# A change to a kernel

A Trainium2 kernel in Tile. Each change is traced through the code before it is run; then its result is given, and at the end why.

## The inputs

From the reference program:

~~~python
D_MODEL = 1024
BATCH = 1
SEQ = 512
DEPTH = 2
D_MIX = D_MODEL
FOX_HEADS = 8
FOX_HEAD_DIM = 64
FOX_WIDTH = FOX_HEADS * FOX_HEAD_DIM
Q_BLOCK = 128
S5_WIDTH = D_MIX - FOX_WIDTH
S5_GROUP = 16
S5_GROUPS = S5_WIDTH // S5_GROUP
S5_STATE = 64
EVEN_IN = 3 * FOX_WIDTH + FOX_HEADS + S5_WIDTH
MLSTM_HEADS = 8
MLSTM_HEAD_DIM = D_MIX // MLSTM_HEADS
MLSTM_CHUNK = 64
CONV_WIDTH = 4
ODD_IN = 4 * D_MIX + 2 * MLSTM_HEADS
N_GROUPS = 4
EXPERTS_PER_GROUP = 4
N_EXPERTS = N_GROUPS * EXPERTS_PER_GROUP
EXPERT_TOP_K = 2
D_EXPERT = 256
DN_ALPHA = (2 * DEPTH) ** 0.25
DN_BETA = (8 * DEPTH) ** -0.25
N_EVEN = (DEPTH + 1) // 2
N_ODD = DEPTH // 2
LN_EPS = 1e-5
kernel_name = 'fox_s5_mlstm_hmoe_deepnorm_trunk'
~~~

The reference program's inputs, by name, type and shape:

~~~text
x: float32 [1, 512, 1024]
ln_g: float32 [2, 2, 1024]
ln_b: float32 [2, 2, 1024]
even_w_in: float32 [1, 1024, 2056]
fox_f_bias: float32 [1, 8]
s5_a_re: float32 [1, 32, 64]
s5_a_im: float32 [1, 32, 64]
s5_log_dt: float32 [1, 32]
s5_b_re: float32 [1, 32, 64, 16]
s5_b_im: float32 [1, 32, 64, 16]
s5_c_re: float32 [1, 32, 16, 64]
s5_c_im: float32 [1, 32, 16, 64]
s5_d: float32 [1, 32, 16]
s5_w_glu: float32 [1, 512, 512]
s5_b_glu: float32 [1, 512]
even_w_out: float32 [1, 1024, 1024]
odd_w_in: float32 [1, 1024, 4112]
mlstm_conv_w: float32 [1, 4, 2048]
mlstm_conv_b: float32 [1, 2048]
mlstm_i_bias: float32 [1, 8]
mlstm_f_bias: float32 [1, 8]
odd_w_out: float32 [1, 1024, 1024]
moe_w_group: float32 [2, 1024, 4]
moe_b_group: float32 [2, 4]
moe_w_expert: float32 [2, 4, 1024, 4]
moe_b_expert: float32 [2, 4, 4]
moe_w_gate: float32 [2, 16, 1024, 256]
moe_w_up: float32 [2, 16, 1024, 256]
moe_w_down: float32 [2, 16, 256, 1024]
~~~

## The kernel

This version passes the check below. Parts that the changes do not touch are left out, as marked.

~~~python
from contextlib import ExitStack
import numpy as np
import concourse.bass as bass
import concourse.tile as tile
from concourse import mybir
from concourse.masks import make_identity
F32 = mybir.dt.float32
F32R = mybir.dt.float32r
BF16 = mybir.dt.bfloat16
I32 = mybir.dt.int32
AF = mybir.ActivationFunctionType
ALU = mybir.AluOpType
AX = mybir.AxisListType
PSUM = bass.MemoryType.PSUM
DRAM = bass.MemoryType.DRAM
ALPHA = 4.0 ** 0.25
EPS = 1e-5
MAGIC = 12582912.0
LOG2E = 1.4426950408889634
TWO_PI = 6.283185307179586
S5_AT = 1, 1, 2
QK_AT = 1, 3
NLAST = 2
def _f(x):
    return float(np.float32(x))
def _parts(value, bits):
    out = []
    rest = value
    for b in bits[:-1]:
        m = np.floor(np.log2(abs(rest)))
        q = 2.0 ** (b - 1 - m)
        p = np.round(rest * q) / q
        out.append(float(p))
        rest -= p
    out.append(_f(rest))
    return out
LN2_P = _parts(0.6931471805599453, (12, 24))
PI2_P = _parts(TWO_PI, (9, 9, 24))
class Trunk:
    def __init__(self, ctx, tc, I, out, dbg=None, stop=None):
        self.tc, self.nc, self.I, self.out = tc, tc.nc, I, out
        self.dbg = dbg or {}
        self.stop = stop
        self.piece_i = 0
# ... lines 45 to 47 left out
        def pool(name, bufs=1, **kw):
            return ctx.enter_context(tc.tile_pool(name=name, bufs=bufs, **kw))
        self.cp = pool("const")
        self.sp = pool("data")
        self.ps = pool("psum", space=PSUM)
        self.dr = pool("dram", space=DRAM)
        self.consts()
    BUFS = {"raw": 1, "raw2": 1, "wh": 2, "wl": 2, "x8": 4, "ca": 2, "s2": 9, "a": 9,
            "t": 5, "pt": 8, "xr": 4}
    def t(self, tag, shape, dtype=F32):
        self.n += 1
        return self.sp.tile(shape, dtype, tag=tag, bufs=self.BUFS[tag], name=f"{tag}_{self.n}")
    def sm(self, tag, shape, dtype=F32, bufs=2):
        self.n += 1
        return self.sp.tile(shape, dtype, tag=tag, bufs=bufs, name=f"{tag}_{self.n}")
    def p(self, tag, shape, dtype=F32):
        self.n += 1
        return self.ps.tile(shape, dtype, tag=tag, bufs=2,
                            name=f"{tag}_{self.n}")
    def D(self, name, ap):
        if name in self.dbg:
            self.nc.sync.dma_start(self.dbg[name], ap)
    def consts(self):
        nc, cp, I = self.nc, self.cp, self.I
        self.s5prm = cp.tile([128, 3, 32], F32, name="s5prm")
        nc.gpsimd.dma_start(self.s5prm, I["s5p"])
        self.ident = cp.tile([128, 128], F32, name="ident")
        make_identity(nc, self.ident)
        self.identb = cp.tile([128, 128], BF16, name="identb")
        nc.vector.tensor_copy(self.identb, self.ident)
        mf = self.t("t", [128, 128])
        nc.gpsimd.memset(mf, 0.0)
        nc.gpsimd.affine_select(mf, mf, pattern=[[-1, 128]], compare_op=ALU.is_ge,
                                fill=-1e30, base=0, channel_multiplier=1)
        self.maskqk = cp.tile([128, 128], BF16, name="maskqk")
        nc.vector.tensor_copy(self.maskqk, mf)
        mg = self.t("t", [128, 128])
        nc.gpsimd.memset(mg, 0.0)
        nc.gpsimd.affine_select(mg, mg, pattern=[[1, 128]], compare_op=ALU.is_ge,
                                fill=-1e30, base=0, channel_multiplier=-1)
        self.maskjt = cp.tile([128, 128], BF16, name="maskjt")
        nc.vector.tensor_copy(self.maskjt, mg)
# ... lines 90 to 93 left out
        self.tri = cp.tile([128, 128], BF16, name="tri")
        nc.vector.tensor_copy(self.tri, tr)
        self.onesb = cp.tile([128, 128], BF16, name="onesb")
# ... lines 97 to 103 left out
        self.sel = cp.tile([128, 2, 8], F32R, name="sel")
        nc.vector.tensor_copy(self.sel, sl)
        self.onesr = cp.tile([128, 1], F32R, name="onesr")
        nc.vector.tensor_copy(self.onesr, self.onesb[:, 0:1])
        self.ones = cp.tile([128, 1], F32, name="ones")
        nc.gpsimd.memset(self.ones, 1.0)
        self.nhalf = cp.tile([128, 1], F32, name="nhalf")
        nc.gpsimd.memset(self.nhalf, -0.5)
        self.sgn2 = cp.tile([128, 1], F32, name="sgn2")
        nc.gpsimd.memset(self.sgn2[0:64], 1.0)
        nc.gpsimd.memset(self.sgn2[64:128], -1.0)
        self.low = cp.tile([128, 5, 4, 4], BF16, name="low")
# ... lines 116 to 118 left out
        self.eoff = cp.tile([128, 16], F32, name="eoff")
        nc.gpsimd.iota(self.eoff, pattern=[[1, 16]], base=0, channel_multiplier=0,
                       allow_small_or_imprecise_dtypes=True)
        self.rover = cp.tile([128, 4], F32, name="rover")
        nc.gpsimd.iota(self.rover, pattern=[[128, 4]], base=2048, channel_multiplier=1,
                       allow_small_or_imprecise_dtypes=True)
        self.rgap = cp.tile([128, 4], F32, name="rgap")
        nc.vector.tensor_scalar(self.rgap, self.rover, -1.0, 2560.0, op0=ALU.mult, op1=ALU.add)
        self.iota1 = cp.tile([128, 128], F32, name="iota1")
        nc.gpsimd.iota(self.iota1, pattern=[[1, 128]], base=1, channel_multiplier=0,
                       allow_small_or_imprecise_dtypes=True)
        self.yd = self.dr.tile([2561, 1024], F32, name="yd")
        self.yo = [self.dr.tile([6145, 512], F32, name=f"yo{i}") for i in range(2)]
        self.cd = self.dr.tile([8192, 16], F32, name="cd")
        self.co = self.dr.tile([8192, 16], F32, name="co")
        self.xr = [None] * 4
    def router_consts(self):
        nc, cp = self.nc, self.cp
        rw = self.t("t", [128, 2, 8, 20])
        nc.gpsimd.dma_start(rw, self.I["rw"].rearrange("p l (k j) -> p l k j", k=8))
# ... lines 139 to 142 left out
        self.rw = cp.tile([128, 2, 8, 20], F32, name="rw")
        self.rs = cp.tile([128, 2, 20], F32, name="rs")
        self.rb = cp.tile([128, 2, 20], F32, name="rb")
# ... lines 146 to 152 left out
        ps = self.p("sm", [128, 2, 2, 20])
# ... lines 154 to 157 left out
    def zero_rows(self, i):
# ... lines 159 to 167 left out
        nc.sync.dma_start(own[:, 2 * i:2 * i + 2, :], z[:, None, :].to_broadcast([128, 2, 512]))
        last = self.yd[0:2048, :].rearrange("(p e) (h d) -> p (e h) d", p=128, h=2)[:, 32 - 2 * NLAST:, :]
        if i < NLAST:
            nc.sync.dma_start(last[:, 2 * i:2 * i + 2, :], z[:, None, :].to_broadcast([128, 2, 512]))
    def split(self, h, l, src, scale=None, eng=None):
        nc = self.nc
        if scale is None:
            a = nc.scalar.copy(h, src)
            b = (eng or nc.vector).tensor_sub(l, src, h.bitcast(F32))
            return a, b
        else:
            nc.scalar.activation(h, src, AF.Copy, scale=scale)
            nc.vector.scalar_tensor_tensor(l, src, scale, h.bitcast(F32),
                                           op0=ALU.mult, op1=ALU.subtract)
    def prefetch(self, shape, *a, **kw):
        self.ahead.append(self.load_piece(shape, *a, fresh=True, **kw))
    def load_piece(self, shape, htag="wh", ltag="wl", rtag="raw", eng=None, fresh=False, chunks=None, at=None, deps=None):
        nc = self.nc
        if self.ahead and not fresh:
            return self.ahead.pop(0)
        src = self.I["w"][self.piece_i if at is None else at]
        self.piece_i += at is None
        if rtag == "a":
            n = shape[1] // 2
            raws = [self.t("a", [128, 1024]) for _ in range(2)]
            for i, raw in enumerate(raws):
                nc.sync.dma_start(raw, src[:, i * 1024:(i + 1) * 1024])
            h = self.t(htag, shape, F32R)
            l = self.t(ltag, shape, F32R)
            for i, raw in enumerate(raws):
                cs = np.s_[:, i * n:(i + 1) * n, :]
                self.split(h[cs], l[cs], raw.rearrange("p (a b) -> p a b", a=n), eng=eng)
            return h, l
        raw = self.t(rtag, [128, 2048])
        h = self.t(htag, shape, F32R)
        l = self.t(ltag, shape, F32R)
        rv = raw.rearrange("p (a b) -> p a b", a=shape[1])
        if chunks is None:
            nc.sync.dma_start(raw, src)
            for ins, d in zip(self.split(h, l, rv, eng=eng), deps or ()):
                self.after(ins, [d])
        else:
            sv = src.rearrange("p (a b) -> p a b", a=shape[1])
            n = shape[1] // 4
            for c in range(4):
                cs = np.s_[:, c * n:(c + 1) * n, :]
                nc.sync.dma_start(rv[cs], sv[cs])
                chunks(c)
                self.split(h[cs], l[cs], rv[cs])
        return h, l
    def mm3(self, ps, a, b, first, last, ai, bi):
        nc = self.nc
        aH, aL = a
        bH, bL = b
        nc.tensor.matmul(ps, lhsT=aH[ai], rhs=bH[bi], start=first, stop=False)
        nc.tensor.matmul(ps, lhsT=aH[ai], rhs=bL[bi], start=False, stop=False)
        nc.tensor.matmul(ps, lhsT=aL[ai], rhs=bH[bi], start=False, stop=last)
    def load_ln(self, i):
        nc = self.nc
        g = self.t("a", [128, 1024])
        nc.sync.dma_start(g, self.I["ln"][2 * i:2 * i + 1, :].to_broadcast([128, 1024]))
        b = self.t("a", [128, 1024])
        nc.sync.dma_start(b, self.I["ln"][2 * i + 1:2 * i + 2, :].to_broadcast([128, 1024]))
        return g, b
    def rstd(self, ve):
        rs = self.sm("lnrs", [128, 1])
        self.last_pow = self.nc.gpsimd.tensor_tensor(rs, ve, self.nhalf, op=ALU.pow)
        return rs
    def ln_stats(self, y):
        V = self.nc.vector
        st = self.sm("lnst", [128, 2, 6])
        for i in range(2):
            V.bn_stats(st[:, i, :], y[:, i * 512:(i + 1) * 512])
        mv = self.sm("lnmv", [128, 2])
        V.bn_aggr(mv, st)
        ve = self.sm("lnve", [128, 1])
        V.tensor_scalar(ve, mv[:, 1:2], EPS, None, op0=ALU.add)
        return mv[:, 0:1], self.rstd(ve)
    def ln_apply(self, y, gb, mu, rs):
        V = self.nc.vector
        g, b = gb
        V.scalar_tensor_tensor(y, y, mu, g, op0=ALU.subtract, op1=ALU.mult)
        V.scalar_tensor_tensor(y, y, rs, b, op0=ALU.mult, op1=ALU.add)
    def ln_sums(self, y, s, gb):
        nc = self.nc
        V = nc.vector
        g, b = gb
        mu = self.sm("lnmu", [128, 1], bufs=4)
        V.tensor_scalar(mu, s[:, 0:1], s[:, 1:2], -1.0 / 1024, op0=ALU.add, op1=ALU.mult)
        yield
        q = self.sm("lns", [128, 1], bufs=4)
        junk = self.t("t", [128, 1024], BF16)
        self.last_act = nc.scalar.activation(junk, y, AF.Square, bias=mu, accum_out=q)
        V.scalar_tensor_tensor(y, y, mu, g, op0=ALU.add, op1=ALU.mult)
        ve = self.sm("lnve", [128, 1])
        V.tensor_scalar(ve, q, 1.0 / 1024, EPS, op0=ALU.mult, op1=ALU.add)
        rs = self.rstd(ve)
        yield
        self.last_ln = V.scalar_tensor_tensor(y, y, rs, b, op0=ALU.mult, op1=ALU.add)
        yield
    def proj_T(self, w, cols, x):
        ps = self.p("pj", [128, 512])
        for k in range(8):
            self.mm3(ps, w, (x[k // 4][0], x[k // 4][1]), k == 0, k == 7,
                     np.s_[:, k, cols], np.s_[:, k % 4, :])
        return ps
    def proj_tok(self, x, evac, eng=None):
        w = self.load_piece([128, 8, 256], eng=eng)
        for tp in range(2):
            ps = self.p("pj", [128, 2, 256])
            for i in range(2):
                tb = 2 * tp + i
                for k in range(8):
                    self.mm3(ps[:, i, :], x[k // 4], w, k == 0, k == 7,
                             np.s_[:, k % 4, tb * 128:(tb + 1) * 128], np.s_[:, k, :])
            evac(tp, ps)
            yield
    def gate_rows(self, w, x, m):
        ps = self.p("sm", [m, 512])
        for k in range(8):
            self.mm3(ps, w, x[k // 4], k == 0, k == 7, np.s_[:, k, :], np.s_[:, k % 4, :])
        return ps
    def small_w(self, name, m):
        nc = self.nc
        raw = self.t("t", [128, 8 * 40])
        nc.sync.dma_start(raw[:, :8 * m], self.I[name])
        h = self.t("pt", [128, 8, 40], F32R)
        l = self.t("pt", [128, 8, 40], F32R)
        self.split(h[:, :, :m], l[:, :, :m], raw[:, :8 * m].rearrange("p (a b) -> p a b", a=8))
        return h[:, :, :m], l[:, :, :m]
    def log_sigmoid(self, z):
        nc = self.nc
        ab = self.t("t", [8, 512])
        nc.vector.scalar_tensor_tensor(ab, z, -1.0, z, op0=ALU.mult, op1=ALU.min)
        e = self.t("t", [8, 512])
        nc.scalar.activation(e, ab, AF.Exp)
        ln = self.t("t", [8, 512])
        nc.scalar.activation(ln, e, AF.Ln, bias=1.0)
        nc.vector.scalar_tensor_tensor(z, z, 0.0, ln, op0=ALU.min, op1=ALU.subtract)
        return z
    def row_pair(self, src, name):
        nc = self.nc
        r = self.t("t", [128, 512], F32R)
        nc.gpsimd.memset(r.bitcast(F32), 0.0)
        nc.scalar.activation(r[0:8], src, AF.Copy, scale=-1.0)
        nc.vector.scalar_tensor_tensor(r[32:40], src, -1.0, r[0:8].bitcast(F32),
                                       op0=ALU.mult, op1=ALU.subtract)
        return r
    def mixer0(self):
        nc = self.nc
        x = [(self.t("x8", [128, 4, 512], F32R), self.t("x8", [128, 4, 512], F32R)) for _ in range(2)]
        raw = [self.t("ca", [128, 4, 512]) for _ in range(2)]
        def load_x(c):
            for i in (2 * c, 2 * c + 1):
                q, k = i // 4, i % 4
                nc.sync.dma_start(raw[q][:, k, :], self.I["xT"][q][:, k, :])
                sp = self.split(x[q][0][:, k, :], x[q][1][:, k, :], raw[q][:, k, :])
                if i == 0:
                    self.first_x = sp[1]
        ud = [self.dr.tile([8, 128, 64], F32, name=f"ud{b}") for b in range(4)]
# ... lines 328 to 354 left out
            def evac_v(tp, ps):
                vt = self.t("a", [128, 2, 2, 256], F32R)
                self.split(vt[:, 0], vt[:, 1], ps)
                vv.append(vt)
# ... lines 359 to 383 left out
    def fox_pair(self, pr, x, v, cneg):
# ... lines 385 to 391 left out
        for hh in range(2):
# ... lines 393 to 395 left out
            P = []
# ... lines 397 to 427 left out
    def s5_tmp(self, shape=(128, 32), dtype=F32):
        return self.sm("s5t", list(shape), dtype, bufs=11)
    def s5_exp(self, x, deps=()):
        nc, T = self.nc, self.s5_tmp
        xc = T()
# ... lines 433 to 456 left out
    def s5_params(self):
        nc, I, T, cp = self.nc, self.I, self.s5_tmp, self.cp
        V = nc.vector
        prm = self.s5prm
        are, aim, ldt = prm[:, 0, :], prm[:, 1, :], prm[:, 2, :]
        box, at = self.t("raw2", [128, 2048]), [0]
        def keep(n=None):
            m = 32 * (n or 1)
            at[0] += m
            v = box[:, at[0] - m:at[0]]
            return v if n is None else v.rearrange("p (a b) -> p a b", a=n)
# ... lines 468 to 470 left out
        V.tensor_tensor(ad, are, dt, op=ALU.mult)
        ph = T()
        V.tensor_tensor(ph, aim, dt, op=ALU.mult)
# ... lines 474 to 476 left out
        V.tensor_scalar(n, n, MAGIC, None, op0=ALU.subtract)
# ... lines 478 to 480 left out
        V.tensor_scalar(x, ph, 0.5, None, op0=ALU.mult)
        x2 = T()
        V.tensor_tensor(x2, x, x, op=ALU.mult)
# ... lines 484 to 486 left out
        def horner(coefs):
            q = T()
            V.tensor_scalar(q, x2, coefs[-1], None, op0=ALU.mult)
            for c in coefs[-2:0:-1]:
                V.scalar_tensor_tensor(q, q, c, x2, op0=ALU.add, op1=ALU.mult)
            return q
# ... lines 493 to 495 left out
        V.scalar_tensor_tensor(sh, sq, 1.0, x, op0=ALU.add, op1=ALU.mult)
        ch = T()
        V.tensor_scalar(ch, cq, 1.0, None, op0=ALU.add)
        co = T()
        V.tensor_tensor(co, sh, sh, op=ALU.mult)
        V.tensor_scalar(co, co, -2.0, 1.0, op0=ALU.mult, op1=ALU.add)
        si = T()
        V.scalar_tensor_tensor(si, sh, 2.0, ch, op0=ALU.mult, op1=ALU.mult)
        ss = T()
        V.tensor_scalar(ss, si, sgn2, -1.0, op0=ALU.mult, op1=ALU.mult)
        PR, PI = keep(9), keep(9)
# ... lines 507 to 511 left out
        V.tensor_tensor(lim, mag, si, op=ALU.mult)
# ... lines 513 to 515 left out
        V.tensor_tensor(den, are, are, op=ALU.mult)
        d2 = T()
        V.tensor_tensor(d2, aim, aim, op=ALU.mult)
        V.tensor_tensor(den, den, d2, op=ALU.add)
        V.reciprocal(den, den)
        ZR, ZI = keep(), keep()
        a1, a2 = T(), T()
        V.tensor_tensor(a1, num, are, op=ALU.mult)
        V.tensor_tensor(a2, lim, aim, op=ALU.mult)
        V.tensor_tensor(a1, a1, a2, op=ALU.add)
        V.tensor_tensor(ZR, a1, den, op=ALU.mult)
        V.tensor_tensor(a1, lim, are, op=ALU.mult)
        V.tensor_tensor(a2, num, aim, op=ALU.mult)
        V.tensor_tensor(a1, a1, a2, op=ALU.subtract)
        V.scalar_tensor_tensor(ZI, a1, sgn2, den, op0=ALU.mult, op1=ALU.mult)
# ... lines 531 to 547 left out
        V.tensor_tensor(R8, mag, mag, op=ALU.mult)
        V.tensor_tensor(R8, R8, R8, op=ALU.mult)
        V.tensor_tensor(R8, R8, R8, op=ALU.mult)
# ... lines 551 to 558 left out
        CS = []
        for i in range(2):
            C_, S_ = keep(9), keep(9)
# ... lines 562 to 574 left out
    def s5_batch(self, b, ud):
        nc, I, s5 = self.nc, self.I, self.s5
        V, G = nc.vector, nc.gpsimd
        E = V if b == 0 else G
# ... lines 579 to 594 left out
        def outer(out, tr, ti, m1, m2):
            sh = [128, 4, 8, 16]
            for h in range(2):
                g4 = slice(h * 4, h * 4 + 4)
                o = out[:, g4]
                t2 = self.t("pt", sh)
                E.tensor_tensor(o, tr[:, :, g4].rearrange("p s g -> p g s")[:, :, :, None].to_broadcast(sh),
                                m1[:, g4, None, :].to_broadcast(sh), op=ALU.mult)
                V.tensor_tensor(t2, ti[:, :, g4].rearrange("p s g -> p g s")[:, :, :, None].to_broadcast(sh),
                                m2[:, g4, None, :].to_broadcast(sh), op=ALU.mult)
                V.tensor_tensor(o, o, t2, op=ALU.add)
        def rows(x):
            return x.rearrange("p g s c -> p g (s c)")
# ... lines 608 to 610 left out
        WT = self.t("xr", [128, 8, 128])
# ... lines 612 to 616 left out
        CP = self.t("xr", [128, 8, 8, 16])
# ... lines 618 to 622 left out
        TT = self.t("xr", [128, 8, 128])
        last = G.memset(TT, 0.0)
        for q in range(2):
# ... lines 626 to 630 left out
            KT = self.t("pt", [16, 4, 128])
# ... lines 632 to 635 left out
        U = self.t("s2", [128, 8, 64])
        nc.sync.dma_start(U, ud.rearrange("s (c g) j -> (s c) g j", g=8))
        C = self.t("s2", [128, 8, 64])
        S = self.t("s2", [128, 8, 64])
# ... lines 640 to 646 left out
        self.after(G.tensor_tensor(v4(t1), lo(c0), hi(c1), op=ALU.mult), [last] if b == 0 else [])
# ... lines 648 to 659 left out
        V.tensor_tensor(t1, C, bp, op=ALU.mult)
        V.tensor_tensor(t2, S, sw, op=ALU.mult)
        V.tensor_tensor(t1, t1, t2, op=ALU.subtract)
# ... lines 663 to 667 left out
        XH = self.t("s2", [128, 8, 64])
        G.memset(XH[:, :, 0:1], 0.0)
        V.tensor_tensor(t1, C, t2, op=ALU.mult)
        V.tensor_tensor(sw, S, sw, op=ALU.mult)
# ... lines 672 to 678 left out
        yd = self.dr.tile([8, 128, 64], F32, name=f"yd5_{b}")
# ... lines 680 to 686 left out
        V.tensor_scalar(q, q, 0.044715, 1.0, op0=ALU.mult, op1=ALU.add)
        G.tensor_tensor(q, q, yt, op=ALU.mult)
        nc.scalar.activation(q, q, AF.Tanh, scale=0.7978845608028654)
        V.scalar_tensor_tensor(yt, q, 1.0, yt, op0=ALU.add, op1=ALU.mult)
# ... lines 691 to 698 left out
        self.after(nc.vector.tensor_scalar(bg, bg, 0.5, None, op0=ALU.mult), [dep])
# ... lines 700 to 718 left out
    def after(self, ins, deps):
        for d in deps:
            self.tc.add_manual_dep(ins.ins, d.ins.name, mybir.DependencyInfo(
                mybir.DependencyClass.NoSync, mybir.DependencyReason.DATA), reason="slot order")
    def out_proj(self, cat, xsrc, lnid, deps):
        nc = self.nc
        W = []
# ... lines 726 to 734 left out
        for tb in range(4):
# ... lines 736 to 753 left out
            for n in range(2):
                tp = self.p("tp", [128, 4, 128])
                for k in range(4):
                    nc.tensor.transpose(tp[:, k, :], y[:, (4 * n + k) * 128:(4 * n + k + 1) * 128], self.ident)
                yT = self.t("s2", [128, 4, 128])
                nc.scalar.copy(yT[:, 0:2], tp[:, 0:2])
# ... lines 760 to 766 left out
            self.route(tb, lnid // 2, gb, lT, mu, rs, first)
        self.D(f"x1_{lnid}", self.xr[0])
    def route(self, tb, layer, gb, lT, mu, rs, first):
        nc = self.nc
        V = nc.vector
        x = self.xr[tb]
        self.flush()
        lp = self.p("sm", [128, 20])
        nc.tensor.transpose(lp, lT, self.ident[0:20, 0:20])
        for _ in first:
            pass
        xs = (self.t("a", [128, 1024], F32R), self.t("a", [128, 1024], F32R))
        lg = self.sm("rlg", [128, 5, 4])
        lf = lg.rearrange("p a b -> p (a b)")
# ... lines 781 to 788 left out
        V.tensor_tensor(gt, lj, li, op=ALU.is_gt)
        V.tensor_tensor(eq, lj, li, op=ALU.is_equal)
        V.tensor_tensor(eq, eq, self.low, op=ALU.mult)
        V.tensor_tensor(gt, gt, eq, op=ALU.add)
        rk = self.sm("rrk", [128, 5, 4])
        V.tensor_reduce(rk, gt, axis=AX.X, op=ALU.add)
        mx = self.sm("rmx", [128, 5])
        V.tensor_reduce(mx, lg, axis=AX.X, op=ALU.max)
# ... lines 797 to 805 left out
        V.tensor_copy(selb, sel.rearrange("p a b -> p (a b)"))
        spl = self.split(xs[0], xs[1], x)
        if tb == 0:
            self.selbs, self.cm, self.xs, self.ses = [], [], [], []
            self.rows = self.sm("rrow", [128, 4, 2])
            self.pos = self.sm("rpos", [128, 4, 2], I32)
        self.selbs.append(selb)
        self.xs.append(xs)
        cnt = self.p("sm", [128, 16])
        for i in range(tb + 1):
            nc.tensor.matmul(cnt, lhsT=self.tri if i == tb else self.onesb, rhs=self.selbs[i],
                             start=i == 0, stop=i == tb)
        s16 = sel.rearrange("p a b -> p (a b)")
        cm = self.sm("rcm", [128, 16], bufs=8)
        cmi = V.scalar_tensor_tensor(cm, cnt, 1.0, s16, op0=ALU.add, op1=ALU.mult)
        self.routed = spl[0], cmi
        self.cm.append(cm)
        v = self.sm("rv", [128, 16])
        V.scalar_tensor_tensor(v, cnt, 16.0, self.eoff, op0=ALU.mult, op1=ALU.add)
        sv = self.sm("rsv", [128, 16])
        rows = self.rows[:, tb]
        ssum = self.sm("rss", [128, 1])
        V.scalar_tensor_tensor(sv, v, 1.0, s16, op0=ALU.mult, op1=ALU.mult, accum_out=ssum)
        V.tensor_reduce(rows[:, 0:1], sv, axis=AX.X, op=ALU.max)
        V.tensor_tensor(rows[:, 1:2], ssum, rows[:, 0:1], op=ALU.subtract)
        pos = self.pos[:, tb]
        V.tensor_copy(pos, rows)
        gs = self.sm("rgsum", [128, 1])
        V.tensor_reduce(gs, ex[:, 0, :], axis=AX.X, op=ALU.add)
        se = self.sm("rse", [128, 16], bufs=5)
        self.ses.append(se)
        es = self.sm("res", [128, 1])
        V.scalar_tensor_tensor(se, ex[:, 1:5, :].rearrange("p a b -> p (a b)"), 1.0, s16,
                               op0=ALU.mult, op1=ALU.mult, accum_out=es)
        V.tensor_tensor(es, es, gs, op=ALU.mult)
        V.reciprocal(es, es)
        V.tensor_scalar(se, se, es, None, op0=ALU.mult)
        def scatter(r, deps=False):
            ins = nc.gpsimd.indirect_dma_start(
                out=self.cd[:, :], out_offset=bass.IndirectOffsetOnAxis(ap=pos[:, r:r + 1], axis=0),
                in_=se, in_offset=None)
            if deps:
                self.after(ins, [self.last_pow])
        for r in range(2):
            if tb < 2 or tb == 2 and r == 0:
                scatter(r)
            else:
                self.later.append(lambda r=r: scatter(r, tb < 3))
        if tb == 3:
# ... lines 855 to 860 left out
    def flush(self):
        for f in self.later:
            f()
        self.later = []
    def sources(self):
        V = self.nc.vector
        T = lambda dt=F32: self.sm("rsr", [128, 4, 2], dt, bufs=4)
        rows, d, last, e = self.rows, T(), T(), T(I32)
        V.tensor_scalar(e, self.pos, 15, None, op0=ALU.bitwise_and)
        V.tensor_scalar(last, e, 15.5 - NLAST, None, op0=ALU.is_ge)
        V.scalar_tensor_tensor(last, rows, 2047.5, last, op0=ALU.is_lt, op1=ALU.mult)
        V.tensor_copy(d[:, :, 0], self.rover)
        V.scalar_tensor_tensor(d[:, :, 1], rows[:, :, 0], 2047.5, self.rgap, op0=ALU.is_ge, op1=ALU.mult)
        V.tensor_tensor(d[:, :, 1], d[:, :, 1], self.rover, op=ALU.add)
        V.tensor_tensor(d, d, rows, op=ALU.subtract)
        V.scalar_tensor_tensor(d, rows, 2047.5, d, op0=ALU.is_ge, op1=ALU.mult)
        V.tensor_tensor(rows, rows, d, op=ALU.add)
        V.tensor_scalar(d, rows, -1.0, 2560.0, op0=ALU.mult, op1=ALU.add)
        V.tensor_tensor(d, d, last, op=ALU.mult)
        V.tensor_tensor(rows, rows, d, op=ALU.add)
        self.src = self.sm("rsrc", [128, 4, 2], I32)
        V.tensor_copy(self.src, rows)
    MOE_TAGS = (("wh", "wl"), ("x8", "x8"))
    MOE_RAW = "raw", "ca", "ca"
    def moe_piece(self, base, i, j):
        return self.load_piece([128, 2, 1024] if i % 3 == 2 else [128, 4, 512], *self.MOE_TAGS[j % 2],
                               "raw2" if j == 3 else self.MOE_RAW[(j - (j > 3)) % 3], at=base + i,
                               eng=self.nc.gpsimd if i % 3 == 2 and i < 42 or i in (42, 45) else None,
                               deps=self.routed if j == 3 else None)
    def hidden(self, gu):
        nc = self.nc
        th = self.t("t", [128, 256])
        nc.scalar.activation(th, gu[:, 0:256], AF.Tanh, scale=0.5)
        nc.vector.scalar_tensor_tensor(th, th, 1.0, gu[:, 0:256], op0=ALU.add, op1=ALU.mult)
        nc.vector.scalar_tensor_tensor(th, th, 0.5, gu[:, 256:512], op0=ALU.mult, op1=ALU.mult)
        tp = self.p("sm", [128, 2, 128])
        for k in range(2):
            nc.tensor.transpose(tp[:, k, :], th[:, k * 128:(k + 1) * 128], self.ident)
        return tp
    def tok_T(self, x):
        for q in range(2):
            tp = self.p("tp", [128, 4, 128])
            for k in range(4):
                kk = q * 4 + k
                self.nc.tensor.transpose(tp[:, k, :], x[:, kk * 128:(kk + 1) * 128], self.ident)
            yield q, tp
    def dispatch(self, cms, ks, back=None):
# ... lines 908 to 910 left out
        for i in range(2):
            oh = self.t("t", [128, 2, n], F32R)
            for j in range(2):
                for m, c in enumerate(cms):
                    ins = nc.vector.tensor_scalar(oh[:, j, m * 128:(m + 1) * 128], self.iota1, c[2 * i + j], None,
                                                  op0=ALU.is_equal)
                    if len(self.banked) == 4:
                        self.after(ins, [self.banked[3][1]])
                ohs.append(oh[:, j, :])
        for m in range(n // 128 if back is not None else 0):
            tp = self.p("tp", [128, 512])
            for tb in range(4):
                nc.tensor.transpose(tp[:, tb * 128:(tb + 1) * 128], ohs[tb][:, m * 128:(m + 1) * 128].bitcast(F32),
                                    self.ident)
            o = self.t("pt", [128, 512], F32R)
            nc.scalar.copy(o, tp)
            back.append(o)
        for q in range(8 // ks):
            tp = self.p("tp", [128, ks, n])
            for k in range(ks):
                cs = slice((q * ks + k) * 128, (q * ks + k + 1) * 128)
                for tb in range(4):
                    for i in range(2):
                        nc.tensor.matmul(tp[:, k, :], lhsT=self.xs[tb][i][:, cs], rhs=ohs[tb],
                                         start=tb + i == 0, stop=tb + i == 4)
            yield q, tp
    def dispatch_first(self):
# ... lines 938 to 945 left out
        for q in range(4):
            tp = self.p(("pj", "mm")[q % 2], [128, 2, 256])
            self.banks.append(tp)
            for k in range(2):
                cs = slice((2 * q + k) * 128, (2 * q + k + 1) * 128)
                for tb in range(3):
                    for i in range(2):
                        nc.tensor.matmul(tp[:, k, :], lhsT=self.xs[tb][i][:, cs], rhs=ohs[tb],
                                         start=k + tb + i == 0, stop=False)
                yield
    def onehots(self, oh, tb):
        for m in range(2):
            self.nc.vector.tensor_scalar(oh[:, m * 128:(m + 1) * 128], self.iota1, self.cm[tb][:, m:m + 1], None,
                                         op0=ALU.is_equal)
    def dispatch_rest(self):
        for q, tp in enumerate(self.banks):
            for k in range(2):
                cs = slice((2 * q + k) * 128, (2 * q + k + 1) * 128)
                for i in range(2):
                    self.nc.tensor.matmul(tp[:, k, :], lhsT=self.xs[3][i][:, cs], rhs=self.oh3,
                                          start=False, stop=k + i == 2)
            yield q, tp
    def pair_parts(self, p, out, back=None):
        cms = [[c[:, e:e + 1] for c in self.cm] for e in (2 * p, 2 * p + 1)]
        for q, tp in self.dispatch(cms, 2, back) if p else self.dispatch_rest():
            if p % 2:
                hl = [self.t("s2", [128, 2, 256], F32R) for _ in range(2)]
            else:
                if q % 2 == 0:
                    full = [self.t("xr", [128, 4, 256], F32R) for _ in range(2)]
                hl = [f[:, (q % 2) * 2:(q % 2) * 2 + 2, :] for f in full]
            self.banked.append(self.split(hl[0], hl[1], tp))
# ... lines 978 to 980 left out
    def experts(self, layer):
# ... lines 982 to 993 left out
        nc.sync.dma_start(cb, self.cd[0:2048, :].rearrange("(p e) c -> p (e c)", e=16))
        back, last, gus, xs, used = [], [], {}, {0: x}, iter(range(48))
        prep = None
        def gate_up(e):
            es = slice((e % 2) * 128, (e % 2 + 1) * 128)
            gus[e] = gu = self.p("pj", [128, 512])
            for q in range(2):
                w = self.moe_piece(base, 3 * e + q, next(used))
                for k in range(4):
                    xk = xs[e // 2][q * 4 + k]
                    self.mm3(gu, xk, w, q == 0 and k == 0, q == 1 and k == 3, np.s_[:, es], np.s_[:, k, :])
        for e in range(16):
            if e % 2 == 0 and e < 14:
                xs[e // 2 + 1] = []
                prep = self.pair_parts(e // 2 + 1, xs[e // 2 + 1], back if e == 12 else None)
            if e < 15:
                gate_up(e)
# ... lines 1011 to 1018 left out
            c = cb[:, 17 * e:17 * e + 1]
            if e < 16 - NLAST:
                yo = self.t("a", [128, 1024])
            else:
                yo = (self.t("a", [128, 1024], F32R), self.t("a", [128, 1024], F32R))
                last.append(yo)
            for n in range(2):
                ns = np.s_[n * 512:(n + 1) * 512]
                ps = self.p("mm", [128, 512])
                for k in range(2):
                    self.mm3(ps, hT, w, k == 0, k == 1, np.s_[:, k, :], np.s_[:, k, ns])
                if e < 16 - NLAST:
                    nc.scalar.activation(yo[:, ns], ps, AF.Copy, scale=c)
                else:
                    self.split(yo[0][:, ns], yo[1][:, ns], ps, scale=c)
            if e < 16 - NLAST:
                nc.scalar.dma_start(yd[e], yo)
            if e == 15 - NLAST:
                self.gather()
                gb = self.load_ln(2 * layer + 1)
        self.piece_i += 48
        return back, last, gb
    def gather(self):
        nc = self.nc
        for tb in range(4):
            self.xr[tb] = self.t("xr", [128, 1024])
            nc.scalar.activation(self.xr[tb], self.xs[tb][0].bitcast(F32), AF.Copy, scale=ALPHA)
            nc.vector.scalar_tensor_tensor(self.xr[tb], self.xs[tb][1].bitcast(F32), ALPHA, self.xr[tb],
                                           op0=ALU.mult, op1=ALU.add)
        for r in range(2):
            for tb in range(4):
                nc.gpsimd.indirect_dma_start(
                    out=self.xr[tb], out_offset=None, in_=self.yd[:, :],
                    in_offset=bass.IndirectOffsetOnAxis(ap=self.src[:, tb, r:r + 1], axis=0),
                    compute_op=ALU.add)
    def overflow(self, layer, base):
        nc = self.nc
        yds = [y[1:6145, :].rearrange("(q p e) d -> q e p d", p=128, e=16) for y in self.yo]
        rv = nc.values_load(self.maxcnt[0:1, 0:1], min_val=0, max_val=1024)
        with self.tc.If(rv > 128):
            cs = self.dr.tile([128, 4, 16], F32, name=f"cs{layer}")
            for tb in range(4):
                nc.sync.dma_start(cs[:, tb, :], self.cm[tb])
            z = self.t("t", [128, 512])
            nc.gpsimd.memset(z, 0.0)
            for h in range(2):
                nc.sync.dma_start(self.co.rearrange("(h p a) b -> h p (a b)", h=2, p=128)[h], z)
            for tb in range(4):
                for r in range(2):
                    nc.gpsimd.indirect_dma_start(
                        out=self.co[:, :], in_=self.ses[tb], in_offset=None,
                        out_offset=bass.IndirectOffsetOnAxis(ap=self.pos[:, tb, r:r + 1], axis=0))
            cd = self.co.rearrange("(q p e) c -> q e p c", p=128, e=16)
            for r in range(1, 4):
                with self.tc.For_i(0, 16, 1) as e:
                    def chunk(q, k):
                        w = self.t("t", [128, 512])
                        nc.sync.dma_start(w, self.I["w"][bass.ds(e * 3 + (base + q), 1), :, k * 512:(k + 1) * 512]
                                          .rearrange("a p d -> (a p) d"))
                        return w
                    cc = self.sm("occ", [128, 4])
                    nc.sync.dma_start(cc, cs[:, :, bass.ds(e, 1)].rearrange("p a b -> p (a b)"))
                    cb = self.sm("ocb", [128, 1])
                    nc.sync.dma_start(cb, cd[r, bass.ds(e, 1), :, bass.ds(e, 1)].rearrange("a p c -> (a p) c"))
                    nc.vector.tensor_scalar(cc, cc, 128.0 * r, None, op0=ALU.subtract)
                    gu = self.p("sm", [128, 512])
                    for q, tp in self.dispatch([[cc[:, tb:tb + 1] for tb in range(4)]], 4):
                        xT = self.t("t", [128, 4, 128])
                        nc.vector.tensor_copy(xT, tp)
                        for k in range(4):
                            nc.tensor.matmul(gu, lhsT=xT[:, k, :], rhs=chunk(q, k),
                                             start=q == 0 and k == 0, stop=q == 1 and k == 3)
                    tp = self.hidden(gu)
                    hT = self.t("pt", [128, 2, 128])
                    nc.vector.tensor_copy(hT, tp)
                    for n in range(2):
                        ps = self.p("tp", [128, 512])
                        for k in range(2):
                            nc.tensor.matmul(ps, lhsT=hT[:, k, :], rhs=chunk(2, 2 * k + n), start=k == 0, stop=k == 1)
                        yo = self.t("t", [128, 512])
                        nc.vector.tensor_scalar(yo, ps, cb, None, op0=ALU.mult)
                        nc.sync.dma_start(yds[n][r - 1, bass.ds(e, 1)].rearrange("a p d -> (a p) d"), yo)
            src = self.sm("osrc", [128, 4, 2], I32, bufs=1)
            nc.vector.tensor_scalar(src, self.pos, 2047, 0, op0=ALU.subtract, op1=ALU.max)
            own = self.yd[2048:2560, :].rearrange("(a p) d -> a p d", p=128)
            for tb in range(4):
                for n in range(2):
                    ys = []
                    for r in range(2):
                        ys.append(self.t("t", [128, 512]))
                        nc.gpsimd.indirect_dma_start(
                            out=ys[r], out_offset=None, in_=self.yo[n][:, :],
                            in_offset=bass.IndirectOffsetOnAxis(ap=src[:, tb, r:r + 1], axis=0))
                    nc.vector.tensor_tensor(ys[0], ys[0], ys[1], op=ALU.add)
                    nc.sync.dma_start(own[tb][:, n * 512:(n + 1) * 512], ys[0])
    def moe(self, layer, done):
        nc = self.nc
        back, last, gb = self.experts(layer)
        ln = []
        for tb in range(6):
            if tb < 4:
                x = self.xr[tb]
                s = self.sm("lnsm", [128, 2], bufs=4)
                for n in range(2):
                    ns = np.s_[n * 512:(n + 1) * 512]
                    ps = self.p("pj" if n == 0 else "mm", [128, 512])
                    for i in range(NLAST):
                        for j in range(2):
                            nc.tensor.matmul(ps, lhsT=back[i][:, tb * 128:(tb + 1) * 128], rhs=last[i][j][:, ns],
                                             start=i + j == 0, stop=i == NLAST - 1 and j == 1)
                    nc.vector.scalar_tensor_tensor(x[:, ns], ps, 1.0, x[:, ns], op0=ALU.mult, op1=ALU.add,
                                                   accum_out=s[:, n:n + 1])
                ln.append(self.ln_sums(x, s, gb))
                next(ln[tb])
            if 0 < tb < 5:
                next(ln[tb - 1])
            if tb > 1:
                next(ln[tb - 2])
                if tb == 2 and layer == 0:
                    self.prefetch([128, 8, 256], deps=(self.last_act, self.last_ln))
                done(tb - 2, self.xr[tb - 2])
    def x_parts(self):
        self.x = [(self.t("x8", [128, 4, 512], F32R), self.t("x8", [128, 4, 512], F32R)) for _ in range(2)]
    def x_T(self, tb, x):
        if tb == 0:
            self.x_parts()
        for q, tp in self.tok_T(x):
            qs = np.s_[:, :, tb * 128:(tb + 1) * 128]
            self.split(self.x[q][0][qs], self.x[q][1][qs], tp)
    def mlstm_gates(self, x):
        nc = self.nc
        V = nc.vector
        w = self.small_w("ifw", 40)
        ps = self.gate_rows(w, x, 40)
# ... lines 1153 to 1163 left out
        V.tensor_tensor_scan(Gm, a, a, 0.0, op0=ALU.max, op1=ALU.max)
        self.ng = self.t("s2", [128, 512], F32R)
        nc.gpsimd.memset(self.ng.bitcast(F32), 0.0)
        for src, p in ((Gm, 0), (Fc, 64)):
            if p:
                V.tensor_tensor(Fc, Fc, Gm, op=ALU.add)
            nc.scalar.activation(self.ng[p:p + 8], src, AF.Copy, scale=-1.0)
            V.scalar_tensor_tensor(self.ng[p + 32:p + 40], src, -1.0, self.ng[p:p + 8].bitcast(F32),
                                   op0=ALU.mult, op1=ALU.subtract)
        yield
        tp = self.p("tp", [128, 4, 8])
        for tb in range(4):
            nc.tensor.transpose(tp[:, tb, :], a[:, tb * 128:(tb + 1) * 128], self.ident[0:8, 0:8])
        self.acol = self.sm("acol", [128, 4, 8], bufs=1)
        nc.scalar.copy(self.acol, tp)
    def conv_silu(self, ps, i):
        nc = self.nc
        V = nc.vector
        y = self.t("t", [128, 512])
        nc.scalar.activation(y, ps, AF.Identity, scale=self.cw[:, i, 3:4], bias=self.cb[:, i:i + 1])
        for d in (1, 2, 3):
            V.scalar_tensor_tensor(y[:, d:], ps[:, :512 - d], self.cw[:, i, 3 - d:4 - d], y[:, d:],
                                   op0=ALU.mult, op1=ALU.add)
        th = self.t("t", [128, 512])
        nc.scalar.activation(th, y, AF.Tanh, scale=0.5)
        V.scalar_tensor_tensor(y, th, 1.0, y, op0=ALU.add, op1=ALU.mult)
        o = self.t("a", [128, 2, 512], F32R)
        self.split(o[:, 0, :], o[:, 1, :], y)
        return o
    def mixer1(self):
# ... lines 1194 to 1202 left out
        def load_v(pr):
            vs[pr] = v = []
            def evac_v(tp, ps):
                vt = self.t("a", [128, 2, 2, 256], F32R)
                self.split(vt[:, 0], vt[:, 1], ps)
                v.append(vt)
            return self.proj_tok(x, evac_v, nc.gpsimd)
        def load_o(pr):
            w = self.load_piece([128, 8, 256], eng=nc.gpsimd, deps=(self.last_act, self.last_pow) if pr == 0 else None)
            ths[pr] = self.t("a", [128, 2, 512])
            for hh in range(2):
                nc.scalar.activation(ths[pr][:, hh, :], self.proj_T(w, np.s_[hh * 128:(hh + 1) * 128], x),
                                     AF.Tanh, scale=0.5)
                yield
        def load_qk(h):
            w = self.load_piece([128, 8, 256], eng=nc.gpsimd)
            qk[h] = []
            for i in range(2):
                qk[h].append(self.conv_silu(self.proj_T(w, np.s_[i * 128:(i + 1) * 128], x), 8 * i + h))
                yield
# ... lines 1223 to 1228 left out
        for h in range(8):
            W = []
# ... lines 1231 to 1251 left out
    def mlstm_scores(self, h, q, k, W):
        nc = self.nc
        V = nc.vector
        selh = self.sel[:, 0, h:h + 1].to_broadcast([128, 128])
        parts = [(self.t("pt", [128, 512], F32R), self.t("pt", [128, 512], F32R)) for _ in range(3)]
        for jb in range(4):
# ... lines 1258 to 1265 left out
            D = self.t("t", [128, 512])
# ... lines 1267 to 1274 left out
    def mlstm_out(self, h, W, v, th, dst):
        nc = self.nc
        V = nc.vector
# ... lines 1278 to 1293 left out
        V.tensor_tensor(r, r, den, op=ALU.max)
        V.reciprocal(r, r)
        V.scalar_tensor_tensor(r, th[:, h % 2, :], 1.0, r, op0=ALU.add, op1=ALU.mult)
        V.tensor_tensor(r, r, num, op=ALU.mult)
# ... lines 1298 to 1309 left out
        def store(tb, x):
            for n in range(2):
                ns = np.s_[n * 512:(n + 1) * 512]
                self.nc.sync.dma_start(self.out[tb * 128:(tb + 1) * 128, ns], x[:, ns])
        self.moe(1, store)
def make_body(tc, I, out, dbg=None, stop=None):
    with ExitStack() as ctx:
        T = Trunk(ctx, tc, I, out, dbg, stop)
        T.run()
def pack(inp):
    A = lambda n: np.asarray(inp[n])
    C = np.ascontiguousarray
    def kt(w, n):
        return w.reshape(n, 128, -1).transpose(1, 0, 2).reshape(128, 2048)
    P = []
    ew, ow = A("even_w_in")[0], A("odd_w_in")[0]
    def wout(w):
        for j in range(4):
            P.append(kt(w[j * 256:(j + 1) * 256], 2))
# ... lines 1329 to 1333 left out
    def moe(l):
        for e in range(16):
            gu = np.concatenate([A("moe_w_gate")[l, e], A("moe_w_up")[l, e]], axis=1)
            P.append(kt(gu[:512], 4))
            P.append(kt(gu[512:], 4))
            P.append(kt(A("moe_w_down")[l, e], 2))
# ... lines 1340 to 1348 left out
    def vo(base, pr):
        P.append(kt(ow[:, base + pr * 256:base + (pr + 1) * 256], 8))
    def qk(h):
        P.append(kt(np.concatenate([ow[:, h * 128:(h + 1) * 128], ow[:, 1024 + h * 128:1024 + (h + 1) * 128]], 1), 8))
# ... lines 1353 to 1361 left out
    def cols(w, n):
        return w.reshape(8, 128, n).transpose(1, 0, 2).reshape(128, 8 * n)
    x = A("x")[0]
    dup = lambda a: np.concatenate([a, a], 0)
    are, aim = A("s5_a_re")[0].T, A("s5_a_im")[0].T
# ... lines 1367 to 1392 left out
def kernel(**inputs):
    import concourse.bacc as bacc
    from concourse.bass_utils import run_bass_kernel_spmd
    nc = bacc.Bacc("TRN2", target_bir_lowering=False, num_devices=1)
    arrays = pack(inputs)
    I = {k: nc.dram_tensor("in_" + k, v.shape, F32, kind="ExternalInput").ap() for k, v in arrays.items()}
    out = nc.dram_tensor("out_0", (1, 512, 1024), F32, kind="ExternalOutput").ap()
    with tile.TileContext(nc) as tc:
        make_body(tc, I, out[0])
    r = run_bass_kernel_spmd(nc, [{"in_" + k: v for k, v in arrays.items()}], core_ids=[0])
    return r.results[0]["out_0"]
~~~

## The check

Each version is built for the chip and then run in the instruction-level simulator with its race detector on. The run must end, and the outputs must be finite and agree with the reference within bounds. A version can fail by a data race, a semaphore race, a deadlock, NaN or inf, wrong values, a read of memory that it has not written, or a refusal by the build. The simulator fills memory that was never written with NaN and refuses most reads of bytes that still belong to an earlier tile. Tile gives a tile its slot at its first write; tiles of one tag take their slots in the order in which the code first writes them, while other ready work may be reordered; a deadlock over slots is found when the kernel is built.

## Change 1, to the kernel above

~~~diff
--- before.py
+++ after.py
@@ -205,7 +205,8 @@
         if chunks is None:
             nc.sync.dma_start(raw, src)
             for ins, d in zip(self.split(h, l, rv, eng=eng), deps or ()):
-                self.after(ins, [d])
+                if d is not None:
+                    self.after(ins, [d])
         else:
             sv = src.rearrange("p (a b) -> p a b", a=shape[1])
             n = shape[1] // 4
@@ -260,7 +261,7 @@
         self.last_act = nc.scalar.activation(junk, y, AF.Square, bias=mu, accum_out=q)
         V.scalar_tensor_tensor(y, y, mu, g, op0=ALU.add, op1=ALU.mult)
         ve = self.sm("lnve", [128, 1])
-        V.tensor_scalar(ve, q, 1.0 / 1024, EPS, op0=ALU.mult, op1=ALU.add)
+        V.tensor_scalar(ve, q, 1.0 / 1024, EPS / ALPHA ** 2, op0=ALU.mult, op1=ALU.add)
         rs = self.rstd(ve)
         yield
         self.last_ln = V.scalar_tensor_tensor(y, y, rs, b, op0=ALU.mult, op1=ALU.add)
@@ -819,6 +820,8 @@
         cm = self.sm("rcm", [128, 16], bufs=8)
         cmi = V.scalar_tensor_tensor(cm, cnt, 1.0, s16, op0=ALU.add, op1=ALU.mult)
         self.routed = spl[0], cmi
+        if tb == 3:
+            self.after(spl[1], [cmi])
         self.cm.append(cm)
         v = self.sm("rv", [128, 16])
         V.scalar_tensor_tensor(v, cnt, 16.0, self.eoff, op0=ALU.mult, op1=ALU.add)
@@ -839,7 +842,7 @@
                                op0=ALU.mult, op1=ALU.mult, accum_out=es)
         V.tensor_tensor(es, es, gs, op=ALU.mult)
         V.reciprocal(es, es)
-        V.tensor_scalar(se, se, es, None, op0=ALU.mult)
+        V.tensor_scalar(se, se, es, 1.0 / ALPHA, op0=ALU.mult, op1=ALU.mult)
         def scatter(r, deps=False):
             ins = nc.gpsimd.indirect_dma_start(
                 out=self.cd[:, :], out_offset=bass.IndirectOffsetOnAxis(ap=pos[:, r:r + 1], axis=0),
@@ -885,8 +888,8 @@
     def moe_piece(self, base, i, j):
         return self.load_piece([128, 2, 1024] if i % 3 == 2 else [128, 4, 512], *self.MOE_TAGS[j % 2],
                                "raw2" if j == 3 else self.MOE_RAW[(j - (j > 3)) % 3], at=base + i,
-                               eng=self.nc.gpsimd if i % 3 == 2 and i < 42 or i in (42, 45) else None,
-                               deps=self.routed if j == 3 else None)
+                               eng=self.nc.gpsimd if i % 3 == 2 and 2 < i < 42 else None,
+                               deps=self.routed if j == 3 else (None, self.routed[1]) if j in (1, 2) else None)
     def hidden(self, gu):
         nc = self.nc
         th = self.t("t", [128, 256])
@@ -1042,9 +1045,7 @@
         nc = self.nc
         for tb in range(4):
             self.xr[tb] = self.t("xr", [128, 1024])
-            nc.scalar.activation(self.xr[tb], self.xs[tb][0].bitcast(F32), AF.Copy, scale=ALPHA)
-            nc.vector.scalar_tensor_tensor(self.xr[tb], self.xs[tb][1].bitcast(F32), ALPHA, self.xr[tb],
-                                           op0=ALU.mult, op1=ALU.add)
+            nc.vector.tensor_tensor(self.xr[tb], self.xs[tb][0].bitcast(F32), self.xs[tb][1].bitcast(F32), op=ALU.add)
         for r in range(2):
             for tb in range(4):
                 nc.gpsimd.indirect_dma_start(
~~~

### Trace

1. The hunks in order.
 - `load_piece`: a `None` entry in `deps` is skipped. No buffer changes.
 - `ln_sums`: the constant in `ve` goes from `EPS` to `EPS / ALPHA ** 2`.
 - `route`, after `cmi`: for `tb == 3` an ordering edge is added from `spl[1]` to `cmi`. It touches tags "a" and "rcm".
 - `route`, `se`: the normalising multiply gets a second multiply by `1.0 / ALPHA`.
 - `moe_piece`: pieces with i = 2, 42, 45 move their low-part subtraction from GpSimd to Vector. Load positions j = 1, 2 get the edge `(None, self.routed[1])`.
 - `gather`: a ScalarE scaled copy and a Vector multiply-add become one Vector add into `self.xr[tb]`.

2. `load_piece`. `zip(self.split(h, l, rv, eng=eng), deps or ())` pairs the ScalarE copy with entry 0 and the subtraction with entry 1. With `(None, cmi)` only the subtraction is tied. With `deps=None` the zip is empty. Callers with full tuples (`self.last_act, self.last_ln`) behave as before. Nothing dereferences a `None` now.

3. Algebra of the scaling. ALPHA = 4^0.25 = 1.41421, so ALPHA² = 2. Before, the row was y = ALPHA·x + m, normalised as (y − mean)/sqrt(var(y) + 1e-5). After, y' = x + m/ALPHA, hence y = ALPHA·y' and var(y) = 2·var(y'). Then (y − mean)/sqrt(2·var(y') + 1e-5) = (y' − mean')/sqrt(var(y') + 5e-6). `EPS / ALPHA ** 2` is 5e-6, so the two agree, provided every part of m is divided by ALPHA exactly once and x is no longer multiplied.

4. Is each part of m divided once? The per-token weight `se` feeds `scatter`, which writes `self.cd`, and `self.ses`, which `overflow` scatters into `self.co`.
 - Experts 0 to 13: `c = cb[:, 17 * e:17 * e + 1]`, with `cb` loaded from `self.cd`, and `yo` is `AF.Copy, scale=c`. One factor.
 - Experts 14 and 15: `self.split(yo[0][:, ns], yo[1][:, ns], ps, scale=c)`. High part is rounded c·ps; low part is ps·c minus it. One factor, and these reach x through `back` and `last` in `moe`, whose multiplier is 1.0.
 - Overflow: `cb` comes from `cd = self.co.rearrange(...)`, then `nc.vector.tensor_scalar(yo, ps, cb, ...)`. One factor, summed into `self.yd[2048:2560]`.
 Zero rows remain zero. All parts carry exactly one 1/ALPHA.

5. Is `se` scaled before it is scattered? The `tensor_scalar` is traced ahead of both direct `scatter(r)` and the deferred lambdas, so the indirect DMA reads the scaled tile. Its scalars are `es`, a [128,1] pointer, and an fp32 immediate; the kernel has the same form in `V.tensor_scalar(ss, si, sgn2, -1.0, ...)`. The write in place has identical input and output patterns.

6. Does another caller see the new epsilon? `ln_sums` is called in `moe` on `self.xr` for both layers, where the scaling now applies. `ln_stats` keeps `EPS` and returns mean and `rstd`, which fit the `mu, rs` passed to `route`. The body of `out_proj` is partly left out; an epsilon change of 5e-6 there would be small against a unit-size variance anyway.

7. `gather`. New line: `nc.vector.tensor_tensor(self.xr[tb], xs0.bitcast(F32), xs1.bitcast(F32), op=ALU.add)`. Both inputs are [128,1024] SBUF tiles of tag "a" starting at partition 0, so their start quadrants agree and the differing-quadrant hang in the Trainium skill's VectorE page is not met. Output is F32, 1024 wide, in tag "xr". High plus low restores x to the precision the earlier two instructions had.

8. Who frees the four "xr" slots at that point? Even pairs allocate `full` twice for each of q = 0 and q = 2, four tiles. The last even pair is p = 6, read by `gate_up(12)` and `gate_up(13)`. `gather` runs at e = 13, after `gate_up(13)` in code. The Vector add for tb = 0 waits on those PE reads, which need weight splits traced earlier. Formerly ScalarE waited on the same readers. No later work feeds those readers.

9. Who frees the "a" slots? Nine slots hold eight `xs` tiles plus one `yo`. After `gather` come two LN tiles and four `last` tiles, six in all. The `xs` tiles are released by the dispatch matmuls and now by one Vector add each rather than a ScalarE and a Vector read. Pair 7 is created at e = 12; its consumption is in left-out lines, unchanged. The release condition loses one reader and gains none.

10. Does the add order correctly with the accumulating DMAs? `indirect_dma_start(out=self.xr[tb], ..., compute_op=ALU.add)` reads and writes the tile. The Trainium skill's DMA page says nothing holds the bytes between an accumulate's read and write. The accesses name the same tile, so the framework's dependency tracking places the wait behind the add, and r = 1 behind r = 0.

11. The backward edge. `self.after(spl[1], [cmi])` makes an instruction traced earlier wait in issue order for one traced later. Is there a path from `spl[1]` to `cmi`? `cmi` reads `cnt`, `s16` and writes `cm`. `cnt` comes from matmuls on `self.tri`, `self.onesb` and `selbs[0..3]`; `selb` is a copy of `sel`. None reads `xs[1]`. `spl[0]` writes `xs[0]`, and nothing in the chain reads that either. No data path exists.

12. Is there a path through slots? `spl[1]` is the first write of `xs[1]`, tag "a". Between it and `cmi` no other "a" tile is written. `cm` is tag "rcm" with 8 buffers; two layers use four each, so even layer 1's last tile needs no release. `cnt` is tag "sm", two PSUM slots; its predecessors are read by logits and count instructions, not by `spl[1]`. `selb` and `sel` buffers are released by matmuls and route arithmetic. x stays live a little longer, and its slot is needed only by later dispatch. The edge closes no cycle in the printed lines; lines 855 to 860 are left out.

13. Both ends run on Vector: `spl` is called without `eng`, and `cmi` is `V.scalar_tensor_tensor`. A NoSync edge on one engine is honoured by queue order and guards no data here, so it cannot leave a race. Readers of `xs[1]` at tb = 3 keep their own tracked dependency.

14. `moe_piece` edges. `self.routed` must exist when j is 1 or 2. Visible calls are in `gate_up` inside `experts`, with `next(used)` starting at 0; `experts` reads `self.cd` and `self.cm`, which `route` produces, so all four routes were traced. The j = 1 piece is i = 1, on Vector. For j = 2 the piece is i = 2 or 3; i = 2 is now excluded from GpSimd by `2 < i`, so either is Vector. The edge to `cmi` is same-engine.

15. Could these edges block a slot? j = 1 writes an "x8" low tile, j = 2 a "wl" tile, both after `cmi`. `cmi` needs no weight tile. j = 3 already waited on the same instruction, so the chain runs forward. Pieces 42 and 45 on Vector read the same raw tile and write the same F32R tile; operands are legal there as for other pieces.

16. Weighing. The algebra is consistent across cd, co and the last experts. The riskiest addition is the edge from `spl[1]` to a later `cmi`; it is closed by `cmi` reading only `cnt` and `s16`, none of which depends on `xs[1]`. The remaining doubt is a hidden ordering in left-out lines. The forecast is a version that ends with matching outputs.

Verdict before the run: it passes the check (chance of passing: 85 in 100).

### Result

The version passed the check.

## Why change 1 passed

A near version deadlocked:

~~~text
DeadlockException: Deadlock detected!
Tile tp_1198_5822 (needed by I-5823, InstMatmult from kernel.py::1128) is waiting for a slot of tag 'tp' of pool 'psum' (bufs=2); all of that tag's slots are held by tp_1186_5776, tp_1187_5784.
Tile raw_1253_6119 (needed by I-6122, InstDMACopy from kernel.py::209) is waiting for a slot of tag 'raw' of pool 'data' (bufs=1); all of that tag's slots are held by raw_1205_5849.
Tile a_1171_5719 (needed by I-5728, InstTensorScalarPtr from kernel.py::183) is waiting for a slot of tag 'a' of pool 'data' (bufs=9); all of that tag's slots are held by a_1147_5623, a_1148_5625, a_1170_5718, a_613_2892, a_614_2893, a_645_3037, a_646_3038, a_683_3243, a_684_3244.
[cut]
~~~

From that version to this one (the hunks that bear on the fault; 2 others are left out):

~~~diff
--- before.py
+++ after.py
@@ -1046,12 +1043,14 @@
         return back, last, gb
     def gather(self):
+        nc = self.nc
+        for tb in range(4):
+            self.xr[tb] = self.t("xr", [128, 1024])
+            nc.vector.tensor_tensor(self.xr[tb], self.xs[tb][0].bitcast(F32), self.xs[tb][1].bitcast(F32), op=ALU.add)
         for r in range(2):
             for tb in range(4):
-                if r == 0:
-                    self.xr[tb] = self.t("xr", [128, 1024])
-                self.nc.gpsimd.indirect_dma_start(
+                nc.gpsimd.indirect_dma_start(
                     out=self.xr[tb], out_offset=None, in_=self.yd[:, :],
                     in_offset=bass.IndirectOffsetOnAxis(ap=self.src[:, tb, r:r + 1], axis=0),
-                    **(dict(compute_op=ALU.add) if r else {}))
+                    compute_op=ALU.add)
     def overflow(self, layer, base):
         nc = self.nc
@@ -1124,11 +1123,9 @@
                 for n in range(2):
                     ns = np.s_[n * 512:(n + 1) * 512]
-                    ps = self.p(("pj" if n == 0 else "mm") if tb % 2 else "tp", [128, 512])
-                    for j in range(2):
-                        nc.tensor.matmul(ps, lhsT=self.identr, rhs=self.xs[tb][j][:, ns], start=j == 0, stop=False)
+                    ps = self.p("pj" if n == 0 else "mm", [128, 512])
                     for i in range(NLAST):
                         for j in range(2):
                             nc.tensor.matmul(ps, lhsT=back[i][:, tb * 128:(tb + 1) * 128], rhs=last[i][j][:, ns],
-                                             start=False, stop=i == NLAST - 1 and j == 1)
+                                             start=i + j == 0, stop=i == NLAST - 1 and j == 1)
                     nc.vector.scalar_tensor_tensor(x[:, ns], ps, 1.0, x[:, ns], op0=ALU.mult, op1=ALU.add,
                                                    accum_out=s[:, n:n + 1])
~~~

The place most easily broken is tag "a", with nine slots. The four `xs` pairs fill eight. After `gather` the code asks for two layer-norm tiles and, with NLAST = 2, four `last` tiles. These six fit only if the `xs` tiles are released first. In this version their last printed reader is `nc.vector.tensor_tensor(self.xr[tb], self.xs[tb][0].bitcast(F32), self.xs[tb][1].bitcast(F32), op=ALU.add)`, which needs no `last` tile.

The near version dropped that add and read `self.xs[tb][j]` in `moe` through `lhsT=self.identr`. Each such PSUM group closes only with the `last` matmuls. The message lists nine held "a" tiles: six numbered 613 to 684, likely three `xs` pairs, then a_1147 and a_1148, likely the layer-norm tiles, and a_1170. The split waits for a_1171, likely the low half of a `last` pair. Both "tp" slots are held by tp_1186 and tp_1187, likely the tb 0 groups, which need `last` to finish. tp_1198, likely tb 2, therefore cannot start and release its `xs`. The tb 1 pair likely stays held as well, since its n = 1 group takes an "mm" tile that comes in code order behind those of experts 14 and 15. The cycle closes.

The deciding rule comes from Tile's slot rule and the message: a slot is reused only after its tile's readers. The added edge holds too, because `cmi` reads `cnt` and `s16`, not `xs[1]`.

On a chip. No chip run of this version is shown, and a pass in the simulator leaves that open.

The trace in hindsight. One remark in step 9 is wrong: the release condition does not lose a reader and gain none. Each `xs` tile still has one reader in `gather`, and the reader of the high part moves from ScalarE to Vector. Its conclusion stands. Step 9 decided it: eight `xs` tiles plus one `yo` fill nine slots, and the six later tiles fit once the Vector adds and dispatch matmuls have read `xs`. Step 8 supplies the matching release of the four "xr" slots. Steps 11 and 12 close the backward edge. Steps 3 and 4 recount correctly: ALPHA² is 2, the epsilon 5e-6, one factor per part.

Step 4's zero rows, step 9's consumption of pair 7, step 12's end of `route` and step 14's choice of i = 2 or 3 at j = 2 rested on left-out lines. The pass settles their doubts about deadlock and values in the simulator. The trace did not see how close a later reader of `xs` lies to deadlock, though its count holds the facts.

To carry over. When the residual add of a MoE layer is moved or rewritten, find the last reader of the saved activations and check that it does not wait on tiles that need the same tag's slots.
